# A change to a kernel

A Trainium2 kernel in Tile. Each change is traced through the code before it is run; then its result is given, and at the end why.

## The inputs

From the reference program:

~~~python
D_MODEL = 1024
BATCH = 1
SEQ = 512
DEPTH = 2
N_MIXERS = 2
N_GLA_LAYERS = (DEPTH + 1) // 2
N_ATTN_LAYERS = DEPTH // 2
GRID_W = 64
GLA_HEADS = 4
GLA_KEY_DIM = D_MODEL // 2
GLA_VAL_DIM = D_MODEL
GLA_DK = GLA_KEY_DIM // GLA_HEADS
GLA_DV = GLA_VAL_DIM // GLA_HEADS
GLA_GATE_RANK = 16
GLA_GATE_NORMALIZER = 16.0
GLA_CHUNK = 64
GLA_IN_DIM = 2 * GLA_KEY_DIM + 2 * GLA_VAL_DIM + 2 * GLA_GATE_RANK
ATTN_HEAD_DIM = 128
ATTN_Q_HEADS = D_MODEL // ATTN_HEAD_DIM
ATTN_KV_HEADS = 2
ATTN_GROUP = ATTN_Q_HEADS // ATTN_KV_HEADS
ATTN_QKV_DIM = (ATTN_Q_HEADS + 2 * ATTN_KV_HEADS) * ATTN_HEAD_DIM
QUERY_BLOCK = 128
ROPE_THETA = 10000.0
ROPE_PAIRS_PER_AXIS = ATTN_HEAD_DIM // 4
D_FF = 2816
CONV_WIDTH = 3
NORM_EPS = 1e-6
kernel_name = 'hybrid_gla_gqa2drope_convffn_encoder'
_drawn_inputs = setup_inputs
def setup_inputs(seed: int = 0) -> dict:
    key = jax.random.key(seed)
    ks = jax.random.split(key, 20)
    nrm = lambda k, shape, s: jax.random.normal(k, shape, jnp.float32) * s
    NG, NA = N_GLA_LAYERS, N_ATTN_LAYERS
    return {
        'x': nrm(ks[0], (BATCH, SEQ, D_MODEL), 1.0),
        'norm_mix': 1.0 + nrm(ks[1], (DEPTH, D_MODEL), 0.01),
        'norm_ffn': 1.0 + nrm(ks[2], (DEPTH, D_MODEL), 0.01),
        'gla_w_in': nrm(ks[3], (NG, D_MODEL, GLA_IN_DIM), D_MODEL ** -0.5),
        'gla_w_gate_up_f': nrm(ks[4], (NG, GLA_GATE_RANK, GLA_KEY_DIM), GLA_GATE_RANK ** -0.5),
        'gla_b_gate_f': nrm(ks[5], (NG, GLA_KEY_DIM), 0.1),
        'gla_w_gate_up_b': nrm(ks[6], (NG, GLA_GATE_RANK, GLA_KEY_DIM), GLA_GATE_RANK ** -0.5),
        'gla_b_gate_b': nrm(ks[7], (NG, GLA_KEY_DIM), 0.1),
        'gla_norm': 1.0 + nrm(ks[8], (NG, GLA_DV), 0.01),
        'gla_w_out': nrm(ks[9], (NG, GLA_VAL_DIM, D_MODEL), GLA_VAL_DIM ** -0.5),
        'attn_w_qkv': nrm(ks[10], (NA, D_MODEL, ATTN_QKV_DIM), D_MODEL ** -0.5),
        'attn_q_norm': 1.0 + nrm(ks[11], (NA, ATTN_HEAD_DIM), 0.01),
        'attn_k_norm': 1.0 + nrm(ks[12], (NA, ATTN_HEAD_DIM), 0.01),
        'attn_w_out': nrm(ks[13], (NA, ATTN_Q_HEADS * ATTN_HEAD_DIM, D_MODEL),
                          (ATTN_Q_HEADS * ATTN_HEAD_DIM) ** -0.5),
        'ffn_w_up': nrm(ks[14], (DEPTH, D_MODEL, 2 * D_FF), D_MODEL ** -0.5),
        'ffn_w_conv': nrm(ks[15], (DEPTH, CONV_WIDTH, 2 * D_FF), CONV_WIDTH ** -0.5),
        'ffn_b_conv': nrm(ks[16], (DEPTH, 2 * D_FF), 0.01),
        'ffn_w_down': nrm(ks[17], (DEPTH, D_FF, D_MODEL), D_FF ** -0.5),
    }
def setup_inputs(seed=0):
    import zlib
    import numpy as np
    out = dict(_drawn_inputs(seed))
    spreads = {}
    factors = {'norm_mix': 4.313,
     'norm_ffn': 5.795,
     'gla_b_gate_f': 2.853,
     'gla_b_gate_b': 2.903,
     'gla_norm': 8.0,
     'attn_q_norm': 38.552,
     'attn_k_norm': 45.035,
     'ffn_b_conv': 16.48}
    for name, (base, spread) in spreads.items():
        noise = np.random.default_rng([zlib.crc32(name.encode()), seed]).standard_normal(out[name].shape)
        drawn = base * np.exp(spread * noise) if base else spread * noise
        out[name] = __import__('jax').numpy.asarray(drawn.astype(out[name].dtype))
    for name, factor in factors.items():
        out[name] = (out[name] * factor).astype(out[name].dtype)
    return out
~~~

## The kernel

This version passes the check below. Parts that the changes do not touch are left out, as marked.

~~~python
import collections
from contextlib import ExitStack
import concourse.bass as bass
from concourse import mybir
from concourse._compat import with_exitstack
from concourse.masks import make_identity, make_lower_triangular
F32 = mybir.dt.float32
F32R = mybir.dt.float32r
U8 = mybir.dt.uint8
AF = mybir.ActivationFunctionType
ALU = mybir.AluOpType
P = 128
S = 512
D = 1024
KC = D // P
NT = S // P
EPS = 1e-6
GH, DK, DV = 4, 128, 256
CHUNK = 64
QH, HD = 8, 128
DFF = 2816
FC = DFF // P
SEG_BANKS = (("acc", "acc", "pt", "pt"), ("s", "s", "acc", "acc"), ("acc", "pt", "pt", "s"), ("s", "acc", "acc", "acc"))
GATE_STEPS, GATE_LAG = (1, 3, 5, 7, 10, 12, 15, 17), 2
LAGS = (5, 7)
Q_STEPS = {1: (0, (4,) * 4), 2: (4, (3, 3, 2, 2, 2, 2, 2)), 3: (11, (2,) * 8)}
Q_READY = {1: (4, (3, 3, 2, 1, 1, 0, 1)), 2: (11, (3, 2, 2, 1, 1, 1, 0, 1)), 3: (19, (3, 2, 2, 1, 1, 1, 0, 1))}
O_STEPS = (23, 25, 27, 29, 31, 32, 33, 34, 35, 36, 37, 38)
NQ, NPART = 4, 2
PLAIN = ([(c, k) for c in range(4) for k in range(16, 20)] + [(c, k) for c in range(4) for k in (20, 21)]
         + [(c, k) for c in range(4, 8) for k in range(16, 22)])
DOWN_AFTER = {9: 0, 17: 1}
PC_NORM = 0
PC_BG = PC_NORM + 32
PC_QK = PC_BG + 8
PC_N = PC_QK + 4
# ... lines 37 to 57 left out
):
    nc = tc.nc
    pe, act, dve, pool, sync = nc.tensor, nc.scalar, nc.vector, nc.gpsimd, nc.sync
    mm = pe.matmul
    cp = ctx.enter_context(tc.tile_pool(name="cp", bufs=1))
    sp = ctx.enter_context(tc.tile_pool(name="sp", bufs=1))
    pp = ctx.enter_context(tc.tile_pool(name="pp", bufs=1, space=bass.MemoryType.PSUM))
    uid = [0]
    def nm(s):
        uid[0] += 1
        return f"{s}{uid[0]}"
    PS = {"acc": 3, "s": 2, "pt": 2, "po": 1}
    def bank(tag, n):
        return pp.tile([P, S], F32, tag=tag, bufs=PS[tag], name=nm(n))
    def pair(tag, bufs, dt, n):
        return sp.tile([P, 2 * S], dt, tag=tag, bufs=bufs, name=nm(n))
    def big(dt, n):
        return pair("g", 22, dt, n)
    def tmp(tag, n, w=S):
        return sp.tile([P, w], F32, tag=tag, bufs={"u": 4, "t": 6, "sq": 3}[tag], name=nm(n))
    def tiny(w, n, tag="tiny"):
        return sp.tile([P, 8], F32, tag=tag, bufs={"tiny": 36, "tiny2": 4}[tag], name=nm(n))[:, :w]
    x = [cp.tile([P, S], F32, name=f"x{c}") for c in range(KC)]
    prm = cp.tile([P, PC_N], F32, name="prm")
    class Weights:
        def __init__(self):
            self.todo, self.made, self.raw, self.by_dma, self.pending = [], {}, {}, [], []
            self.sums, self.last, self.fine = {}, None, []
        def add(self, src, strips=None, pieces=2):
            for i in strips or range(src.shape[0]):
                self.todo += [(src, i, h) for h in range(pieces)]
                if pieces > 2:
                    self.sums[id(src), i] = {}
        def make(self, key):
            src, i, h = key
            if h == 0 and (id(src), i) not in self.raw:
                t = sp.tile([P, 4 * S], F32, tag="raw", bufs=2, name=nm("raw"))
# ... lines 95 to 111 left out
        def summed(self, raw, sums, h):
# ... lines 113 to 125 left out
            else:
# ... lines 127 to 129 left out
                hi, lo = (sp.tile([P, S], F32R, tag="sq", bufs=3, name=nm(n)) for n in ("wh4", "wl4"))
# ... lines 131 to 133 left out
            if h == 1:
                t = sp.tile([P, 4 * S], F32R, tag="ring", bufs=1, name=nm("ring"))
# ... lines 136 to 146 left out
        def flush(self):
            for lo, r in self.pending:
                pool.dma_start(lo.bitcast(F32), r, accum_op=ALU.add)
            self.pending = []
        def split(self, hi, lo, r, pieces, first):
            n = 2 * S // pieces
            for q in range(pieces):
                sl = slice(q * n, (q + 1) * n)
                if first and q == 0:
                    dve.tensor_copy(hi[:, sl], r[:, sl])
                else:
                    act.activation(hi[:, sl], r[:, sl], AF.Copy)
                dve.tensor_tensor(lo[:, sl], r[:, sl], hi[:, sl].bitcast(F32), ALU.subtract)
        def half(self, src, n, ahead=1):
            return self.piece(src, n // 2, n % 2, ahead)
        def piece(self, src, i, h, ahead):
            key = (id(src), i, h)
            self.flush()
            while key not in self.made:
                self.make(self.todo.pop(0))
            self.ahead(ahead - len(self.made) + 1)
            return self.made.pop(key)
        def ahead(self, n):
            while self.todo and n > 0:
                self.make(self.todo.pop(0))
                n -= 1
    W = Weights()
    up = [w_up[i] for i in range(2)]
    down_w = [w_down[i] for i in range(2)]
    def add_ffn(layer):
        first = 0
        for m, part in DOWN_AFTER.items():
            W.add(up[layer], range(first, m + 1))
            W.add(down_w[layer], range(part * NQ, (part + 1) * NQ), 4)
            at = len(W.todo) - 4 * NQ - 1
            W.todo[at : at + 2] = W.todo[at + 1], W.todo[at]
            first = m + 1
        W.add(up[layer], range(first, FC))
        W.add(down_w[layer], range(NPART * NQ, down_w[layer].shape[0]))
# ... lines 186 to 195 left out
    raw = [sp.tile([P, 4 * S], F32, tag="raw", bufs=2, name=f"first{i}") for i in range(2)]
# ... lines 197 to 203 left out
    identr = cp.tile([P, P], F32R, name="ident")
    dve.tensor_copy(identr, eye)
    ident = identr.bitcast(F32)
# ... lines 207 to 212 left out
    halfneg = cp.tile([P, 8], F32, name="halfneg")
    dve.tensor_copy(halfneg, warm[:, :8])
    ones = cp.tile([P, 1], F32, name="ones")
    dve.memset(ones, 1.0 / D)
    bd = cp.tile([P, 2], F32, name="bd")
    dve.memset(bd, 0.0)
    dve.memset(bd[0:64, 0:1], 1.0 / HD)
    dve.memset(bd[64:128, 1:2], 1.0 / HD)
    def rsqrt_eps(src, w, n, scale=None, tag="tiny"):
        t = tiny(w, n, tag)
        if scale is None:
            dve.tensor_scalar(t, src, EPS, None, ALU.add)
        else:
            dve.tensor_scalar(t, src, scale, EPS, ALU.mult, ALU.add)
        r = tiny(w, n, tag)
        pool.tensor_tensor(r, t, halfneg[:, :w], ALU.pow)
        return r
    def bcast_rows(cols):
        ps = bank("po", "bc")
        for j in range(NT):
            pe.transpose(ps[:, j * P : (j + 1) * P], cols[j], ident)
        return ps
    class Norm:
        def __init__(self, idx):
            self.idx = idx
            self.ss = None
            self.hl = [None] * KC
            self.done = 0
        def chunk(self, c, late=False):
            self.high(c)
            self.low(c)
            if not late:
                self.square(c)
        def weight(self, c):
            return prm[:, PC_NORM + self.idx * KC + c : PC_NORM + self.idx * KC + c + 1]
        def high(self, c):
            t = pair("xhl", 8, F32R, "xhl")
            act.activation(t[:, :S], x[c], AF.Copy, scale=self.weight(c))
            self.hl[c] = (t[:, :S], t[:, S:])
        def low(self, c):
            hi, lo = self.hl[c]
            dve.scalar_tensor_tensor(lo, x[c], self.weight(c), hi.bitcast(F32), ALU.mult, ALU.subtract)
        def square(self, c):
            q = tmp("sq", "sq")
            act.activation(q, x[c], AF.Square)
            if self.ss is None:
                self.ss = q
            else:
                dve.tensor_tensor(self.ss, self.ss, q, ALU.add)
            self.done += 1
        def tokens(self):
            assert self.done == KC
            ps = bank("po", "ms")
            for j in range(NT):
                mm(ps[:, j : j + 1], self.ss[:, j * P : (j + 1) * P], ones, start=True, stop=True)
            self.ms = ps[:, :NT]
            r = rsqrt_eps(self.ms, NT, "rtok")
            self.rtok = cp.tile([P, NT], F32, name=nm("rtok"))
            dve.tensor_copy(self.rtok, r)
        def rows(self):
            b = bcast_rows([self.rtok[:, j : j + 1].to_broadcast([P, P]) for j in range(NT)])
            self.R = sp.tile([P, S], F32, tag="R", bufs=1, name=nm("R"))
            dve.tensor_copy(self.R, b)
    def mm3(ps, wh, wl, mh, ml, start, stop):
        mm(ps, wh, mh, start=start, stop=False)
        mm(ps, wh, ml, start=False, stop=False)
        mm(ps, wl, mh, start=False, stop=stop)
    def feature_steps(wh, wl, hl, ps):
        for k in range(KC):
            sl = slice(k * P, (k + 1) * P)
            mm3(ps, wh[:, sl], wl[:, sl], *hl[k], k == 0, k == KC - 1)
            if k == 2:
                W.flush()
            yield
    def feature_tile(*a):
        for _ in feature_steps(*a):
            pass
    def token_steps(src, i0, hl, ps, width, per_half):
        for hf in range(KC // per_half):
            wh, wl = W.half(src, i0 + hf)
            late = src is w_vg and i0 > 0 and hf == 0
            for kk in range(per_half):
                todo = [(kk, j, i) for j in range(NT - late) for i in range(3)]
                if late and kk == 1:
                    todo += [(k, NT - 1, i) for k in range(2) for i in range(3)]
                if src is w_vg and i0 + hf * per_half + kk < 2:
                    todo.sort(key=lambda a: a[2])
                for a, j, i in todo:
                    k, sl = hf * per_half + a, slice(a * width, (a + 1) * width)
                    mm(ps[j][:, :width], hl[k][i == 2][:, j * P : (j + 1) * P], (wl if i == 1 else wh)[:, sl],
                       start=k == 0 and i == 0, stop=k == KC - 1 and i == 2)
                if kk == 1:
                    W.flush()
                yield
    def token_tiles(*a):
        for _ in token_steps(*a):
            pass
    def out_steps(src, hl, nxt):
        pss, ws = {}, {}
        def part(ng, ks):
            if ng not in pss:
                pss[ng] = [bank("s" if ng % 2 else "acc", "op") for _ in range(2)]
            for k in ks:
                hf, kk = divmod(k, 4)
                if (ng, hf) not in ws:
                    ws[ng, hf] = W.half(src, ng * 2 + hf)
                wh, wl = ws[ng, hf]
                for i, (wt, mv) in enumerate(((wh, hl[k][0]), (wh, hl[k][1]), (wl, hl[k][0]))):
                    for n in range(2):
                        sl = slice((kk * 2 + n) * P, (kk * 2 + n + 1) * P)
                        mm(pss[ng][n], wt[:, sl], mv, start=k == 0 and i == 0, stop=k == KC - 1 and i == 2)
                W.flush()
                yield
        def end(ng):
            for n in range(2):
                c = ng * 2 + n
                dve.tensor_tensor(x[c], x[c], pss[ng][n], ALU.add)
                nxt.chunk(c)
        yield from part(0, range(6))
        yield from part(1, range(6))
        for ng in range(2):
            yield from part(ng, (6, 7))
            end(ng)
        for ng in (2, 3):
            yield from part(ng, range(KC))
            end(ng)
    def gla(norm, nxt):
        norm.high(0)
        W.make(W.todo.pop(0))
        norm.low(0)
        for c in range(1, KC):
            norm.chunk(c, late=True)
        gc = big(F32, "gconst")
        mfull = gc[:, 0 : S + 1]
        gnw = gc[:, 640 : 640 + DV]
        v = [big(F32, "v") for _ in range(NT)]
        g = [big(F32, "g") for _ in range(NT)]
        def seg(i, between=None):
            ps = [bank(tag, "vg") for tag in SEG_BANKS[i]]
            for n, _ in enumerate(token_steps(w_vg, i * 4, norm.hl, ps, S, 2)):
                if between is not None:
                    between(n)
            return ps
        def seg_out(ps, dst, h):
            for j in range(NT):
                o = dst[j][:, h * S : (h + 1) * S]
                r = norm.rtok[:, j : j + 1]
                dve.tensor_scalar(o, ps[j], r, None, ALU.mult)
        ps = seg(0)
        for c in range(KC):
# ... lines 363 to 367 left out
        smask = cp.tile([P, P], U8, name="smask")
        tri = gc[:, 896 : 896 + P]
        make_lower_triangular(nc, tri, val=1.0, diag=False)
        dve.tensor_copy(smask, tri)
        cw = cp.tile([P, 2 * 2 * FC * 4], F32, name="cw")
        rraw = sp.tile([P, KC * 32], F32, tag="sq", bufs=3, name="rraw")
        sync.dma_start(rraw, w_r)
        rw = pair("wh", 3, F32R, "rw")
        rv = rraw.rearrange("p (k o c) -> p k o c", k=KC, o=1)
        rw4 = rw.rearrange("p (k o c) -> p k o c", k=KC, o=4)
        act.activation(rw4[:, :, 0:3, :], rv.to_broadcast([P, KC, 3, 32]), AF.Copy)
        dve.tensor_tensor(rw4[:, :, 3:4, :], rv, rw4[:, :, 0:1, :].bitcast(F32), ALU.subtract)
        graw = sp.tile([P, 4 * S], F32, tag="raw", bufs=2, name="graw")
        for i in range(4):
            sync.dma_start(graw[i * 32 : (i + 1) * 32, : 2 * S], w_gate)
        gst = big(F32R, "gst")
        act.activation(gst, graw[:, : 2 * S], AF.Copy)
        pool.tensor_tensor(gst[64:96, :], graw[64:96, : 2 * S], gst[64:96, :].bitcast(F32), ALU.subtract)
        rp = bank("acc", "rp")
        for k in range(KC):
            for i in range(2):
                mm(rp, rw[:, k * P : (k + 1) * P], norm.hl[k][i], start=k == 0 and i == 0, stop=k == KC - 1 and i == 1)
        norm.rows()
        rf = tmp("t", "rf")
        dve.tensor_tensor(rf, rp, norm.R, ALU.mult)
        rst = sp.tile([P, S], F32R, tag="t", bufs=6, name="rst")
        act.activation(rst, rf, AF.Copy)
        dve.tensor_tensor(rst[32:64, :], rf[32:64, :], rst[32:64, :].bitcast(F32), ALU.subtract)
        EK, FK = {}, {}
        act.preload_act_table_set("natural_log_exp_and_others")
        def gate(n):
            h, d = divmod(n, 2)
            z = bank("po", "z")
            col = (d * GH + h) * P
            mm(z, gst[:, col : col + P], rst, start=True, stop=True)
            b = prm[:, PC_BG + d * GH + h : PC_BG + d * GH + h + 1]
            a = tmp("u", "ga")
            act.activation(a, z, AF.Abs, bias=b)
            m = tmp("t", "gm")
            dve.tensor_scalar(m, z, b, 0.0, ALU.add, ALU.min)
            act.activation(a, a, AF.Exp, scale=-1.0)
            act.activation(a, a, AF.Ln, bias=1.0)
            dve.tensor_tensor(m, m, a, ALU.subtract)
            yield
            a3 = a.rearrange("p (s t) -> p s t", t=P)
            fk, t1 = tiny(4, "fk"), tiny(4, "t1")
            if d == 0:
                dve.tensor_tensor_scan(a, mfull[:, 0:S], m, 0.0, ALU.mult, ALU.add)
                first, second, halves = a[:, 63::P], a[:, 127::P], a3[:, :, :CHUNK]
                here, there = slice(0, 3), slice(1, 4)
            else:
                dve.tensor_tensor_scan(a[:, ::-1], mfull[:, 1 : S + 1][:, ::-1], m[:, ::-1], 0.0,
                                       ALU.mult, ALU.add)
                first, second, halves = a[:, 64::P], a[:, 0::P], a3[:, :, CHUNK:]
                here, there = slice(1, 4), slice(0, 3)
            dve.tensor_copy(t1, first)
            dve.tensor_tensor(fk[:, here], second[:, here], t1[:, there], ALU.add)
            dve.tensor_tensor(halves, halves, t1.rearrange("p (s o) -> p s o", o=1).to_broadcast([P, NT, CHUNK]),
                              ALU.subtract)
            e = big(F32, "ek")
            act.activation(e[:, :S], a, AF.Exp, scale=1.0 / 16)
            act.activation(e[:, S:], a, AF.Exp, scale=-1.0 / 16)
            act.activation(fk[:, here], fk[:, here], AF.Exp, scale=1.0 / 16)
            EK[h, d], FK[h, d] = e, fk
        gates = [gate(n) for n in range(2 * GH)]
        def beside(n):
            for lag in (GATE_LAG, 0):
                if n - lag in GATE_STEPS:
                    next(gates[GATE_STEPS.index(n - lag)], None)
        seg_out(seg(1, beside), v, 1)
        seg_out(seg(2, lambda n: beside(KC + n)), g, 0)
        seg_out(seg(3, lambda n: beside(2 * KC + n)), g, 1)
        oh = [None] * KC
        def proj(h):
            kqt = big(F32, "kq")
            tag = "acc" if h else "pt"
            psk = bank(tag, "k")
            feature_tile(*W.half(w_kq, 2 * h), norm.hl, psk)
            dve.tensor_tensor(kqt[:, S:], psk, norm.R, ALU.mult)
            psq = bank(tag, "q")
            feature_tile(*W.half(w_kq, 2 * h + 1), norm.hl, psq)
            dve.scalar_tensor_tensor(kqt[:, :S], psq, DK ** -0.5, norm.R, ALU.mult, ALU.mult)
            return kqt
        def core(h, kqt, then):
            ends = big(F32, "end")
            ends = [ends[:, :S], ends[:, S:]]
            for d in range(2):
                e, f = EK[h, d], ends[d]
                dve.tensor_tensor(e[:, S:], e[:, S:], kqt[:, S:], ALU.mult)
                dve.tensor_tensor(e[:, :S], e[:, :S], kqt[:, :S], ALU.mult)
                sup = slice(0, 3) if d == 0 else slice(1, 4)
                v3 = lambda t: t.rearrange("p (s t) -> p s t", t=P)[:, sup, :]
                pool.tensor_tensor(v3(f), v3(e[:, S:]), FK[h, d][:, sup].rearrange("p (s o) -> p s o", o=1)
                                   .to_broadcast([P, 3, P]), ALU.mult)
            orders, keys = ([0, 1, 2], [3, 2, 1]), []
            for d, order in enumerate(orders):
                kt = bank("pt", "kt")
                for i, s in enumerate(order):
                    pe.transpose(kt[:, i * P : (i + 1) * P], ends[d][:, s * P : (s + 1) * P], ident)
                kts = tmp("t", "kts")
                act.activation(kts[:, : 3 * P], kt[:, : 3 * P], AF.Copy)
                keys.append(kts)
            at = tmp("t", "at")
            banks = []
            for d in range(2):
                e = EK[h, d]
                b = bank("acc" if h == GH - 1 else "s", "in")
                for s in range(NT):
                    o = s * P
                    mm(b[:, o : o + P], e[:, S + o : S + o + P], e[:, o : o + P], start=True, stop=True)
                banks.append(b)
            act.activation(at, banks[0], AF.Copy)
            def upper():
                dve.copy_predicated(at3, msk, banks[1].rearrange("p (s c) -> p s c", c=P))
            at3 = at.rearrange("p (s c) -> p s c", c=P)
            msk = smask.rearrange("p (o c) -> p o c", o=1).to_broadcast([P, NT, P])
            st = {}
            hs = slice(h * DV, (h + 1) * DV)
            for d, order in enumerate(orders):
                kts = keys[d]
                sa = tmp("t", "sa")
                sb = tmp("t", "sb") if d == 0 else st["b"]
                st["b"] = sb
                step = 1 if d == 0 else -1
                kv = bank("acc", "kv")
                kv2 = bank("po", "kv2")
                place = [kv[:, :DV], kv[:, DV:], kv2[:, :DV]]
                slot = [sa[:, :DV], sa[:, DV:], sb[:, d * DV : (d + 1) * DV]]
                for i, s in enumerate(order):
                    mm(place[i], kts[:, i * P : (i + 1) * P], v[s][:, hs], start=True, stop=True)
                act.activation(slot[0], place[0], AF.Copy)
                for i in (1, 2):
                    last = dve.scalar_tensor_tensor(slot[i], slot[i - 1], FK[h, d][:, order[i] : order[i] + 1],
                                                    place[i], ALU.mult, ALU.add)
                for i, s in enumerate(order):
                    st[d, s + step] = slot[i]
                if d == 0:
                    with tc.issue_after(last.ins) if h == GH - 1 else ExitStack():
                        upper()
            if then is not None:
                then()
            oss = tiny(4, "oss")
            og = []
            for s in range(NT):
                if s % 2 == 0:
                    bo = bank("s", "o")
                po = bo[:, (s % 2) * DV : (s % 2 + 1) * DV]
                parts = [(at[:, s * P : (s + 1) * P], v[s][:, hs])]
                for d in range(2):
                    if (d, s) in st:
                        parts.append((EK[h, d][:, s * P : (s + 1) * P], st[d, s]))
                for i, (l, r) in enumerate(parts):
                    mm(po, l, r, start=i == 0, stop=i == len(parts) - 1)
                og.append(po)
            for s in range(NT):
                junk = tmp("sq", "junk", DV)
                act.activation(junk, og[s], AF.Square, accum_out=oss[:, s : s + 1])
            ors = rsqrt_eps(oss, NT, "ors", 1.0 / DV)
            for s in range(NT):
                dve.scalar_tensor_tensor(g[s][:, hs], og[s], ors[:, s : s + 1], g[s][:, hs], ALU.mult, ALU.mult)
        def tail(h):
            for c in (2 * h, 2 * h + 1):
                tp = bank("pt", "tp")
                for s in range(NT):
                    pe.transpose(tp[:, s * P : (s + 1) * P], g[s][:, c * P : (c + 1) * P], ident)
                t = pair("xhl", 8, F32R, "oT")
                act.activation(t[:, :S], tp, AF.Copy)
                dve.tensor_tensor(t[:, S:], tp, t[:, :S].bitcast(F32), ALU.subtract)
                oh[c] = (t[:, :S], t[:, S:])
        kqt = proj(0)
        for j in range(NT):
            act.activation(g[j], g[j], AF.Silu)
            pool.tensor_tensor(g[j].rearrange("p (h c) -> p h c", c=DV), g[j].rearrange("p (h c) -> p h c", c=DV),
                               gnw.rearrange("p (o c) -> p o c", o=1).to_broadcast([P, GH, DV]), ALU.mult)
        for h in range(GH):
            nxtk = proj(h + 1) if h + 1 < GH else None
            core(h, kqt, (lambda: tail(h - 1)) if h else None)
            kqt = nxtk
        sync.dma_start(cw, conv)
        osteps = out_steps(w_gout, oh, nxt)
        for _ in range(12):
            next(osteps)
        tail(GH - 1)
        for _ in osteps:
            pass
        return cw
    def ffn(layer, norm, cw, nxt):
        w_dn = down_w[layer]
        ahead = {(m + i // 2, i % 2): n for m in DOWN_AFTER for i, n in ((-1, 2), (0, 2), (1, 5))}
        plain = {}
        down = []
        quads = {}
        def act_up(m):
            res, pss = [], []
            for t in range(2):
                ps = bank("s" if t else "acc", "up")
                feature_tile(*W.half(up[layer], 2 * m + t, ahead.get((m, t), 1)), norm.hl, ps)
                pss.append(ps)
                if t == 0 and m in DOWN_AFTER:
                    down.append(down_part(DOWN_AFTER[m], m))
                    next(down[-1])
                if m == 0 and t == 0:
                    norm.tokens()
                elif m == 0:
                    norm.rows()
            for t in range(2):
                ps = pss[t]
                cc = ((layer * 2 + t) * FC + m) * 4
                w = lambda i: cw[:, cc + i : cc + i + 1]
                u = tmp("u", "u")
                dve.tensor_tensor(u, ps, norm.R, ALU.mult)
                y = tmp("t", "y")
                act.activation(y, u, AF.Identity, scale=w(1), bias=w(3))
                dve.scalar_tensor_tensor(y[:, 1:], u[:, : S - 1], w(0), y[:, 1:], ALU.mult, ALU.add)
                dve.scalar_tensor_tensor(y[:, : S - 1], u[:, 1:], w(2), y[:, : S - 1], ALU.mult, ALU.add)
                res.append(y)
            act.activation(res[1], res[1], AF.Silu)
            dve.tensor_tensor(res[0], res[0], res[1], ALU.mult)
            return res[0]
        H = S // 2
        def split(y, t, o=0, n=S):
            act.activation(t[:, o : o + n], y, AF.Copy)
            dve.tensor_tensor(t[:, S + o : S + o + n], y, t[:, o : o + n].bitcast(F32), ALU.subtract)
        def prepare(p, y1, y2):
            q = tmp("t", "q")
            b11, b12, b21, b22 = y1[:, :H], y1[:, H:], y2[:, :H], y2[:, H:]
            pool.tensor_tensor(q[:, :H], b22, b12, ALU.subtract)
            pool.tensor_tensor(b12, b11, b12, ALU.subtract)
            t = [big(F32R, "gu") for _ in range(3)]
            if p % 2 == 0:
                quads["half"] = big(F32R, "gu")
            t4 = quads["half"]
            split(y2, t[1])
            split(y1, t[0])
            dve.scalar_tensor_tensor(q[:, H:], b12, -1.0, b22, ALU.mult, ALU.subtract)
            split(q, t[2])
            dve.scalar_tensor_tensor(b21, q[:, H:], -1.0, b21, ALU.mult, ALU.subtract)
            o = (p % 2) * H
            split(b21, t4, o, H)
            half = lambda a, i: (a[:, i : i + H], a[:, S + i : S + i + H])
            quads[p] = {1: half(t[0], 0), 5: half(t[0], H), 2: half(t[1], 0), 3: half(t[1], H),
                        7: half(t[2], 0), 6: half(t[2], H), 4: half(t4, o)}
        PLACE = {1: (0, S), 7: (0, 0), 6: (1, S), 5: (1, 0), 2: (2, 0), 4: (2, S), 3: (3, 0)}
        def down_part(part, m):
            src = w_dn
            pairs = [quads.pop(part * NQ + i) for i in range(NQ)]
            st = [{} for _ in range(NQ)]
            pieces = {}
            def product(n, i, dst, start):
                h, o = PLACE[i]
                if (n, h) not in pieces:
                    pieces[n, h] = W.piece(src, part * NQ + n, h, 3)
                wh, wl = pieces[n, h]
                for j in range(NQ):
                    sl = slice(o + j * P, o + (j + 1) * P)
                    mh, ml = pairs[j][i]
                    for a, (w, m) in enumerate(((wh, mh), (wh, ml), (wl, mh))):
                        mm(dst, w[:, sl], m, start=start and j == 0 and a == 0, stop=j == NQ - 1 and a == 2,
                           skip_group_check=True)
                W.flush()
            def begin(n):
                r = st[n]
                r[1] = bank("acc", "r1")
                product(n, 1, r[1][:, :H], True)
                r[2] = bank("acc", "r2")
                act.activation(r[2][:, :H], r[1][:, :H], AF.Copy)
            begin(0)
            yield
            for n in range(NQ):
                r, c, d = st[n], x[2 * n], x[2 * n + 1]
                r1, r2 = r[1][:, :H], r[2][:, :H]
                product(n, 6, r2, False)
                r3 = bank("s", "r3")[:, :H]
                act.activation(r3, r2, AF.Copy)
                r4 = bank("pt", "r4")[:, :H]
                product(n, 7, r4, True)
                product(n, 2, r1, False)
                product(n, 5, r2, False)
                r5 = tmp("u", "r5", H)
                act.activation(r5, r2, AF.Copy)
                dve.tensor_tensor(c[:, :H], c[:, :H], r1, ALU.add)
                product(n, 4, r3, False)
                if n + 1 < NQ:
                    begin(n + 1)
                two = lambda a: a.rearrange("p (o t) -> p o t", t=H)
                dve.tensor_tensor(two(d), two(d), two(r4).to_broadcast([P, 2, H]), ALU.subtract)
                dve.tensor_tensor(d[:, H:], d[:, H:], r5, ALU.subtract)
                dve.tensor_tensor(d[:, :H], d[:, :H], r3, ALU.subtract)
                product(n, 3, r2, False)
                dve.tensor_tensor(c[:, H:], c[:, H:], r2, ALU.add)
                if n == 1 and m < 2 * NQ * NPART:
                    prepare(m // 2, *late)
        def end(c, ps):
            if nxt is not None or c < KC - 1:
                dve.tensor_tensor(x[c], x[c], ps, ALU.add)
                if nxt is not None:
                    nxt.chunk(c)
                else:
                    sync.dma_start(out[c * P : (c + 1) * P, :], x[c])
            else:
                for sl, queue in ((slice(0, S // 2), sync), (slice(S // 2, S), act)):
                    dve.tensor_tensor(x[c][:, sl], x[c][:, sl], ps[:, sl], ALU.add)
                    queue.dma_start(out[c * P : (c + 1) * P, sl], x[c][:, sl])
        last = late = None
        for m in range(FC):
            y = act_up(m)
            if m >= 2 * NQ * NPART:
                t = big(F32R, "gu")
                split(y, t)
                plain[m] = (t[:, :S], t[:, S:])
            elif m % 2 == 0:
                last = y
            elif m not in DOWN_AFTER:
                prepare(m // 2, last, y)
            if m in DOWN_AFTER:
                late = last, y
                for _ in down[-1]:
                    pass
        cur, open_ = None, {}
        for u, (c, k) in enumerate(PLAIN):
            if u % 8 == 0:
                cur = W.half(w_dn, NPART * NQ * 2 + u // 8)
            sl = slice((u % 8) * P, (u % 8 + 1) * P)
            if c not in open_:
                open_[c] = bank("s" if c == 3 else "acc", "dn")
            mm3(open_[c], cur[0][:, sl], cur[1][:, sl], *plain[k], k == 2 * NQ * NPART, k == FC - 1)
            if k == FC - 1:
                end(c, open_[c])
    def attention(norm, nxt):
        act.preload_act_table_set("natural_log_exp_and_others")
        cs = big(F32, "rope")
        sync.dma_start(cs, rope)
        cos, sin = cs[:, :S], cs[:, S:]
        eps = cp.tile([P, 2 * NT], F32, name="eps")
        eps = {1.0: eps[:, :NT], float(HD): eps[:, NT:]}
        by_block = lambda a: a.rearrange("p (j o) -> p j o", o=1).to_broadcast([P, NT, 2])
        by_two = lambda a: a.rearrange("p (j e) -> p j e", e=2)
        def scale_tok(sq, by, keep):
            ps = bank("pt", "hs")
            for j in range(NT):
                mm(ps[:, 2 * j : 2 * j + 2], sq[:, j * P : (j + 1) * P], bd, start=True, stop=True)
            t = tiny(8, "hs", "tiny2")
            dve.scalar_tensor_tensor(by_two(t), by_two(ps[:, :8]), by, by_block(eps[by]), ALU.mult, ALU.add)
            o = cp.tile([P, 8], F32, name=nm(keep))
            pool.tensor_tensor(o, t, halfneg, ALU.pow)
            return o
        def roped(i, wcol, by, keep, tag="acc"):
            pa, pb = bank(tag, "A"), bank(tag, "B")
            yield from feature_steps(*W.half(qk_order[i], 0), norm.hl, pa)
            yield from feature_steps(*W.half(qk_order[i], 1), norm.hl, pb)
            qa, qb = tmp("sq", "qa"), tmp("sq", "qb")
            act.activation(qa, pa, AF.Square)
            act.activation(qb, pb, AF.Square)
            dve.tensor_tensor(qa, qa, qb, ALU.add)
            yield
            wa, wb = prm[:, wcol : wcol + 1], prm[:, wcol + 1 : wcol + 2]
            t = [tmp("u", "rt") for _ in range(4)]
            rt = ((t[0], pa, wa, cos), (t[2], pa, wa, sin), (t[1], pb, wb, sin), (t[3], pb, wb, cos))
            def turned(n):
                dst, src, w, tab = rt[n]
                dve.scalar_tensor_tensor(dst, src, w, tab, ALU.mult, ALU.mult)
            turned(0)
            yield
# ... lines 731 to 738 left out
            yield
            res = big(F32, "ry")
            res = [res[:, :S], res[:, S:]]
            sub = dve if tag == "s" or keep == "ksc" else pool
            def head(e):
                r = slice(64 * e, 64 * e + 64)
                sub.tensor_tensor(res[e][0:64, :], t[0][r, :], t[1][r, :], ALU.subtract)
                pool.tensor_tensor(res[e][64:128, :], t[2][r, :], t[3][r, :], ALU.add)
                return res[e]
            return head, sc
        def split(y, tile_):
            act.activation(tile_[:, :S], y, AF.Copy)
            dve.tensor_tensor(tile_[:, S:], y, tile_[:, :S].bitcast(F32), ALU.subtract)
        def whole(gen):
            while True:
                try:
                    next(gen)
                except StopIteration as e:
                    return e.value
# ... lines 758 to 770 left out
        heads = {}
        def qpair(i, tag="acc"):
            head, sc = yield from roped(1 + i, PC_QK, float(HD), "qsc", tag)
            for e in range(2):
                y = head(e)
                yield
                t = big(F32R, "q")
                split(y, t)
                heads[2 * i + e] = (t, sc, e)
                yield
        def run(gen, n):
            for _ in range(n):
                next(gen)
# ... lines 784 to 809 left out
        oh = [None] * QH
# ... lines 811 to 824 left out
        def shares(h, j):
            p, sm, rc = probs[h, j]
            dve.reciprocal(rc, sm)
            dve.tensor_scalar(p, p, rc, None, ALU.mult)
            probs[h, j] = p
        ring = sp.tile([P, 4 * S], F32R, tag="ring", bufs=1, name=nm("ring"))
        def copy(h, j):
            n = (h * NT + j) % 5
            if n < 4:
                t = ring[:, n * S : (n + 1) * S]
            else:
                t = sp.tile([P, S], F32R, tag="t", bufs=6, name=nm("pr"))
            act.dma_start(t.bitcast(F32), probs[h, j])
            probs[h, j] = t
# ... lines 839 to 896 left out
def _layout(inputs):
# ... lines 898 to 918 left out
    col = np.tile(np.arange(64, dtype=np.float32), 8)
# ... lines 920 to 932 left out
    def outw(m):
        return con(ks(m).reshape(KC, P, 4, 2, P).transpose(2, 1, 0, 3, 4).reshape(4, P, 4 * S))
    a["w_gout"] = outw(i["gla_w_out"][0])
    w = i["attn_w_qkv"][0]
    def halves(m):
        n = m.shape[1] // 256
        t = m.reshape(KC, P, n, 2, 2, 64)
        return t.transpose(2, 1, 4, 0, 3, 5).reshape(n, P, 4 * S)
# ... lines 941 to 946 left out
    order = []
# ... lines 948 to 956 left out
def kernel(**inputs):
# ... lines 958 to 964 left out
    for name, a in _layout(inputs).items():
        arrays[f"in_{name}_dram"] = a
        args[name] = nc.dram_tensor(f"in_{name}_dram", a.shape, _mybir.dt.from_np(a.dtype), kind="ExternalInput").ap()
    args["out"] = nc.dram_tensor("out_0_dram", (D, S), _mybir.dt.from_np(_np.dtype("float32")), kind="ExternalOutput").ap()
# ... lines 969 to 973 left out
~~~

## The check

Each version is built for the chip and then run in the instruction-level simulator with its race detector on. The run must end, and the outputs must be finite and agree with the reference within bounds. A version can fail by a data race, a semaphore race, a deadlock, NaN or inf, wrong values, a read of memory that it has not written, or a refusal by the build. The simulator fills memory that was never written with NaN and refuses most reads of bytes that still belong to an earlier tile. Tile gives a tile its slot at its first write; tiles of one tag take their slots in the order in which the code first writes them, while other ready work may be reordered; a deadlock over slots is found when the kernel is built.

## Change 1, to the kernel above

~~~diff
--- before.py
+++ after.py
@@ -438,53 +438,75 @@
         seg_out(seg(2, lambda n: beside(KC + n)), g, 0)
         seg_out(seg(3, lambda n: beside(2 * KC + n)), g, 1)
         oh = [None] * KC
-        def proj(h):
+        def kproj(h):
             kqt = big(F32, "kq")
-            tag = "acc" if h else "pt"
-            psk = bank(tag, "k")
+            psk = bank("acc" if h else "pt", "k")
             feature_tile(*W.half(w_kq, 2 * h), norm.hl, psk)
             dve.tensor_tensor(kqt[:, S:], psk, norm.R, ALU.mult)
-            psq = bank(tag, "q")
+            return kqt
+        def qproj(h, kqt):
+            psq = bank("acc" if h else "pt", "q")
             feature_tile(*W.half(w_kq, 2 * h + 1), norm.hl, psq)
             dve.scalar_tensor_tensor(kqt[:, :S], psq, DK ** -0.5, norm.R, ALU.mult, ALU.mult)
-            return kqt
-        def core(h, kqt, then):
-            ends = big(F32, "end")
-            ends = [ends[:, :S], ends[:, S:]]
+        ORDERS = ([0, 1, 2], [3, 2, 1])
+        def f32r(tag, n):
+            return sp.tile([P, S], F32R, tag=tag, bufs={"u": 4, "t": 6}[tag], name=nm(n))
+        def keys(h, kqt):
+            ends, copies = big(F32, "end"), big(F32R, "endr")
             for d in range(2):
-                e, f = EK[h, d], ends[d]
+                e = EK[h, d]
+                f, r = ends[:, d * S : (d + 1) * S], copies[:, d * S : (d + 1) * S]
                 dve.tensor_tensor(e[:, S:], e[:, S:], kqt[:, S:], ALU.mult)
-                dve.tensor_tensor(e[:, :S], e[:, :S], kqt[:, :S], ALU.mult)
                 sup = slice(0, 3) if d == 0 else slice(1, 4)
                 v3 = lambda t: t.rearrange("p (s t) -> p s t", t=P)[:, sup, :]
-                pool.tensor_tensor(v3(f), v3(e[:, S:]), FK[h, d][:, sup].rearrange("p (s o) -> p s o", o=1)
-                                   .to_broadcast([P, 3, P]), ALU.mult)
-            orders, keys = ([0, 1, 2], [3, 2, 1]), []
-            for d, order in enumerate(orders):
-                kt = bank("pt", "kt")
-                for i, s in enumerate(order):
-                    pe.transpose(kt[:, i * P : (i + 1) * P], ends[d][:, s * P : (s + 1) * P], ident)
-                kts = tmp("t", "kts")
-                act.activation(kts[:, : 3 * P], kt[:, : 3 * P], AF.Copy)
-                keys.append(kts)
-            at = tmp("t", "at")
+                dve.tensor_tensor(v3(f), v3(e[:, S:]), FK[h, d][:, sup].rearrange("p (s o) -> p s o", o=1)
+                                  .to_broadcast([P, 3, P]), ALU.mult)
+                cols = slice(sup.start * P, sup.stop * P)
+                act.dma_start(r[:, cols].bitcast(F32), f[:, cols])
+            return copies
+        def inner(h, kqt, copies):
             banks = []
             for d in range(2):
                 e = EK[h, d]
+                dve.tensor_tensor(e[:, :S], e[:, :S], kqt[:, :S], ALU.mult)
                 b = bank("acc" if h == GH - 1 else "s", "in")
                 for s in range(NT):
                     o = s * P
                     mm(b[:, o : o + P], e[:, S + o : S + o + P], e[:, o : o + P], start=True, stop=True)
                 banks.append(b)
+            rows = []
+            for d, order in enumerate(ORDERS):
+                kt = bank("pt", "kt")
+                for i, s in enumerate(order):
+                    pe.transpose(kt[:, i * P : (i + 1) * P].bitcast(F32R),
+                                 copies[:, d * S + s * P : d * S + (s + 1) * P], identr)
+                hi, lo = f32r("t", "kth")[:, : 3 * P], f32r("u", "ktl")[:, : 3 * P]
+                act.activation(hi, kt[:, : 3 * P], AF.Copy)
+                dve.tensor_tensor(lo, kt[:, : 3 * P], hi.bitcast(F32), ALU.subtract)
+                rows.append((hi, lo))
+            at = tmp("t", "at")
             act.activation(at, banks[0], AF.Copy)
-            def upper():
-                dve.copy_predicated(at3, msk, banks[1].rearrange("p (s c) -> p s c", c=P))
             at3 = at.rearrange("p (s c) -> p s c", c=P)
             msk = smask.rearrange("p (o c) -> p o c", o=1).to_broadcast([P, NT, P])
+            dve.copy_predicated(at3, msk, banks[1].rearrange("p (s c) -> p s c", c=P))
+            hi, lo = f32r("u", "ath"), f32r("u", "atl")
+            act.activation(hi, at, AF.Copy)
+            dve.tensor_tensor(lo, at, hi.bitcast(F32), ALU.subtract)
+            return rows, (hi, lo)
+        def values(h):
+            t = sp.tile([P, 4 * S], F32R, tag="ring", bufs=1, name=nm("vr"))
+            for s in range(NT):
+                r = v[s][:, h * DV : (h + 1) * DV]
+                hi = t[:, s * DV : (s + 1) * DV]
+                act.activation(hi, r, AF.Copy)
+                dve.tensor_tensor(t[:, 2 * S + s * DV : 2 * S + (s + 1) * DV], r, hi.bitcast(F32), ALU.subtract)
+            return [(t[:, s * DV : (s + 1) * DV], t[:, 2 * S + s * DV : 2 * S + (s + 1) * DV]) for s in range(NT)]
+        gr = {}
+        def outer(h, rows, at, vs):
             st = {}
             hs = slice(h * DV, (h + 1) * DV)
-            for d, order in enumerate(orders):
-                kts = keys[d]
+            for d, order in enumerate(ORDERS):
+                kh, kl = rows[d]
                 sa = tmp("t", "sa")
                 sb = tmp("t", "sb") if d == 0 else st["b"]
                 st["b"] = sb
@@ -494,55 +516,64 @@
                 place = [kv[:, :DV], kv[:, DV:], kv2[:, :DV]]
                 slot = [sa[:, :DV], sa[:, DV:], sb[:, d * DV : (d + 1) * DV]]
                 for i, s in enumerate(order):
-                    mm(place[i], kts[:, i * P : (i + 1) * P], v[s][:, hs], start=True, stop=True)
+                    sl = slice(i * P, (i + 1) * P)
+                    mm3(place[i], kh[:, sl], kl[:, sl], *vs[s], True, True)
                 act.activation(slot[0], place[0], AF.Copy)
                 for i in (1, 2):
-                    last = dve.scalar_tensor_tensor(slot[i], slot[i - 1], FK[h, d][:, order[i] : order[i] + 1],
-                                                    place[i], ALU.mult, ALU.add)
+                    dve.scalar_tensor_tensor(slot[i], slot[i - 1], FK[h, d][:, order[i] : order[i] + 1],
+                                             place[i], ALU.mult, ALU.add)
                 for i, s in enumerate(order):
                     st[d, s + step] = slot[i]
-                if d == 0:
-                    with tc.issue_after(last.ins) if h == GH - 1 else ExitStack():
-                        upper()
-            if then is not None:
-                then()
-            oss = tiny(4, "oss")
             og = []
             for s in range(NT):
                 if s % 2 == 0:
                     bo = bank("s", "o")
-                po = bo[:, (s % 2) * DV : (s % 2 + 1) * DV]
-                parts = [(at[:, s * P : (s + 1) * P], v[s][:, hs])]
-                for d in range(2):
-                    if (d, s) in st:
-                        parts.append((EK[h, d][:, s * P : (s + 1) * P], st[d, s]))
+                og.append(bo[:, (s % 2) * DV : (s % 2 + 1) * DV])
+                sl = slice(s * P, (s + 1) * P)
+                for i, (l, r) in enumerate(((at[0], vs[s][0]), (at[0], vs[s][1]), (at[1], vs[s][0]))):
+                    mm(og[s], l[:, sl], r, start=s % 2 == 0 and i == 0, stop=False, skip_group_check=True)
+            oss = tiny(4, "oss")
+            for s in range(NT):
+                parts = [(EK[h, d][:, s * P : (s + 1) * P], st[d, s]) for d in range(2) if (d, s) in st]
                 for i, (l, r) in enumerate(parts):
-                    mm(po, l, r, start=i == 0, stop=i == len(parts) - 1)
-                og.append(po)
+                    mm(og[s], l, r, start=False, stop=i == len(parts) - 1, skip_group_check=True)
             for s in range(NT):
                 junk = tmp("sq", "junk", DV)
                 act.activation(junk, og[s], AF.Square, accum_out=oss[:, s : s + 1])
             ors = rsqrt_eps(oss, NT, "ors", 1.0 / DV)
+            gr[h] = big(F32R, "gr")
             for s in range(NT):
                 dve.scalar_tensor_tensor(g[s][:, hs], og[s], ors[:, s : s + 1], g[s][:, hs], ALU.mult, ALU.mult)
+                act.dma_start(gr[h][:, s * DV : (s + 1) * DV].bitcast(F32), g[s][:, hs])
         def tail(h):
-            for c in (2 * h, 2 * h + 1):
+            t3 = gr.pop(h)
+            for c in range(2):
                 tp = bank("pt", "tp")
                 for s in range(NT):
-                    pe.transpose(tp[:, s * P : (s + 1) * P], g[s][:, c * P : (c + 1) * P], ident)
-                t = pair("xhl", 8, F32R, "oT")
+                    pe.transpose(tp[:, s * P : (s + 1) * P].bitcast(F32R),
+                                 t3[:, s * DV + c * P : s * DV + (c + 1) * P], identr)
+                t = big(F32R, "oT") if h < 2 else pair("xhl", 8, F32R, "oT")
                 act.activation(t[:, :S], tp, AF.Copy)
                 dve.tensor_tensor(t[:, S:], tp, t[:, :S].bitcast(F32), ALU.subtract)
-                oh[c] = (t[:, :S], t[:, S:])
-        kqt = proj(0)
+                oh[2 * h + c] = (t[:, :S], t[:, S:])
+        kqt = kproj(0)
+        copies = keys(0, kqt)
         for j in range(NT):
             act.activation(g[j], g[j], AF.Silu)
             pool.tensor_tensor(g[j].rearrange("p (h c) -> p h c", c=DV), g[j].rearrange("p (h c) -> p h c", c=DV),
                                gnw.rearrange("p (o c) -> p o c", o=1).to_broadcast([P, GH, DV]), ALU.mult)
+        qproj(0, kqt)
         for h in range(GH):
-            nxtk = proj(h + 1) if h + 1 < GH else None
-            core(h, kqt, (lambda: tail(h - 1)) if h else None)
-            kqt = nxtk
+            rows, at = inner(h, kqt, copies)
+            if h + 1 < GH:
+                kqt = kproj(h + 1)
+                copies = keys(h + 1, kqt)
+            vs = values(h)
+            if h:
+                tail(h - 1)
+            outer(h, rows, at, vs)
+            if h + 1 < GH:
+                qproj(h + 1, kqt)
         sync.dma_start(cw, conv)
         osteps = out_steps(w_gout, oh, nxt)
         for _ in range(12):
~~~

### Trace

1. The diff, hunk by hunk.
- `proj` becomes `kproj` (one "kq" tile of tag g, one bank) and `qproj` (one bank).
- `keys` replaces the front of `core`: new tiles "end" and "endr" (tag g, 22 slots), FK product moved from Pool to DVE, and two ACT-queue DMAs into "endr".
- `inner` holds the q product, score matmuls, F32R transposes, hi/lo key rows (tags t and u), mask, and hi/lo scores (tag u).
- `values` adds a hi/lo copy of v in tag "ring" (1 slot).
- `outer` uses `mm3` for the states, and the output groups share a bank with one `start`. It adds "gr" (tag g), filled by four DMAs.
- `tail` transposes from "gr"; for h < 2 its result goes to tag g instead of "xhl".
- The driver loop is reordered.

2. Weight order. `kproj(h)` asks for half `2 * h` and `qproj(h)` for `2 * h + 1`. The loop calls kproj 0, qproj 0, kproj 1, qproj 1, up to qproj 3, so the halves are 0 to 7 in sequence. `W.piece` pops them as before, and `feature_steps` still flushes at `k == 2`. `gout` halves follow. The order is unchanged.

3. Are both halves of kqt written before they are read? `keys` reads `kqt[:, S:]`, which `kproj` writes one line earlier. `inner` reads `kqt[:, :S]`. For h=0, `qproj(0, kqt)` precedes the loop. For h=1, `qproj(h + 1, kqt)` ends trip 0. The variable is rebound to head h+1 only after `inner(h, kqt, copies)`. `copies` is rebound at the same place. Closed.

4. Does the copied region cover the transposes? For d=0, `sup` is 0:3 and columns 0:384 are computed and copied; the transposes read s = 0, 1, 2. For d=1, `sup` is 1:4, giving columns 512+128 to 512+512; reads are s = 3, 2, 1. FK was filled over `here`, the same slices. No uncopied column is read.

5. Tag g in code order, against 22 slots. Before the loop: gconst 1, v 4, g 4, EK 8 = 17, with gst finished after the gates. kq0, end0 and endr0 bring 20. gconst ends at the gnw product, end0 at its DMAs, kq0 and endr0 in `inner(0)`: 16. Trip 0 adds kq1, end1, endr1 (19), drops end1 (18), adds gr0 (19), then EK of head 0 ends (17). Trip 1: `inner` drops two (15), three are added (18), end2 drops (17), tail(0) adds two oT (19), gr0 drops (18), gr1 makes 19, EK ends (17). Trip 2 repeats with two more oT and two fewer EK: peak 19. Trip 3 adds only gr3. The peak of 20 fits.

6. Tag u has 4 slots and t has 6. `inner` takes ktl twice, ath and atl: exactly 4 in u, all dead at the end of `outer(h)`, before the next `inner`. In t: kth twice and at, then sa, sb, sa: 6 even without crediting the release of at, which ends at its split. The gate tiles ga, gm and rf, rst were last read earlier. No later allocation is needed to free an earlier one. "ring": `values(h+1)` comes after every read of `vs` in `outer(h)`, and its size 4*S matches the tile already under this tag. The other printed use in `Weights` is the summed path, for pieces above 2, reached only in the feed-forward down part.

7. xhl, 8 slots, held by norm.hl until `qproj(3)`. tail(0) and tail(1) now use tag g. tail(2) runs in trip 3, after `qproj(3)`, so xhl is free. Then four oT tiles plus eight chunks of `nxt` are wanted in `out_steps`. Could chunk 4 in `end(2)` stall against oh[4], read by part 3? Part 3 needs "s" banks, freed by the `x[c]` adds, and these do not wait on `nxt.chunk`. Its weights do not either, so the matmuls can pass the stalled write; the demand is lower than with eight oT tiles in xhl. Closed.

8. PSUM slots. Trip 0: two "s" for scores, two "pt" for kt, one "acc" k, then kv (acc) and kv2 (po) twice, then two "s" for o, then one "acc" q. Score banks end at the `at` copy and `copy_predicated`, before o. Trip 3 uses two "acc" for scores, then one acc at a time. `osteps` then takes two acc and two s; the o banks end at the g products, already written in code. tail(3) has pt free. part(0) with k up to 5 needs oh[0..5], written by tail(0..2). Closed.

9. Accumulation in the o banks. s=0, i=0 has `start=True`, clearing the written bits of the whole 2 KiB bank on all four quadrants and setting columns 0:256. s=1 has `start=False`: columns 256:512 have clear bits, so its first product overwrites and the next two add. The Trainium skill's PSUM page states this idiom, with disjoint columns. s=2 starts the second bank likewise. The EK products then add with `start=False`. st has keys d=0: 1, 2, 3 and d=1: 2, 1, 0, so every s has at least one part and a `stop`. The earlier scheme opened and closed a group per half; here both halves are open together but only one start exists. Could PE take s=1 before the start? Both write one bank of one tile, where Tile keeps two TensorE instructions in queue order, and the starting matmul comes first in code. Closed.

10. State matmuls: `mm3(place[i], kh, kl, *vs[s], True, True)` matches `(ps, wh, wl, mh, ml, start, stop)`. place[0] closes before place[1] clears the bits of the bank; only bits clear, not data. `sl` is by i, and transposes were placed by i; the value index is s = order[i]. Right.

11. Operand legality. FK product on DVE: all SBUF, partition 0. `lo` subtractions have one PSUM input each. Pool touches no PSUM. Transposes take F32R input and `identr`, with the output bitcast to F32R, the input dtype, which is what the PSUM page says a transpose writes. Does the F32R path round? The DMA carries full fp32 bits into the F32R tile; rounding before the hi/lo split would cost precision. `copy` in attention fills F32R tiles by the same bitcast DMA, but the code consuming them is among the lines left out, so this stays a residual risk. A moved transpose that passes bits through gives full precision, and the 3-term products keep hi*lo terms.

12. Ordering of the new DMAs. `act.dma_start` reads f and g after DVE writes; PE reads copies and gr after the DMAs. Tile tracks these tiles and generates all semaphores; the bitcast and slices stay within the tracked tile. gr slices `s * DV` cover 0:1024, and tail reads `s * DV + c * P`, inside them. The DMAs of a tile are separate transfers to disjoint columns. No unordered pair appears.

13. `upper()` and its `issue_after` edge are gone; `copy_predicated` now directly follows the ACT copy of the whole `at`, so data dependence orders it, and the split follows. `values` writes hi at `s * DV` and lo at `2 * S + s * DV`, ending at 2048 = 4 * S. `ExitStack` being unused there does no harm.

14. Weighing: slots, banks, indices and written bits all close. The riskiest new access is the F32R transpose of DMA-filled "endr" and "gr"; the line that covers the bytes of "endr" is `act.dma_start(r[:, cols].bitcast(F32), f[:, cols])`. The residual risks are a build refusal of that operand form or a rounding there. The forecast is that it passes.

Verdict before the run: it passes the check (chance of passing: 82 in 100).

### Result

The version passed the check.

## Why change 1 passed

A near version deadlocked:

~~~text
DeadlockException: Deadlock detected!
Tile oT212_1249 (needed by I-1250, InstActivation from kernel.py::556) is waiting for a slot of tag 'xhl' of pool 'sp' (bufs=8); all of that tag's slots are held by xhl10_137, xhl11_140, xhl12_143, xhl13_146, xhl4_119, xhl7_128, xhl8_131, xhl9_134.
Tile vr290_1604 (needed by I-1605, InstActivation from kernel.py::501) is waiting for a slot of tag 'ring' of pool 'sp' (bufs=1); all of that tag's slots are held by vr253_1439.
Tile kt238_1377 (needed by I-1378, InstMatmult from kernel.py::481) is waiting for a slot of tag 'pt' of pool 'pp' (bufs=2); all of that tag's slots are held by tp211_1244, tp213_1252.
[cut]
~~~

From that version to this one:

~~~diff
--- before.py
+++ after.py
@@ -553,5 +553,5 @@
                     pe.transpose(tp[:, s * P : (s + 1) * P].bitcast(F32R),
                                  t3[:, s * DV + c * P : s * DV + (c + 1) * P], identr)
-                t = pair("xhl", 8, F32R, "oT")
+                t = big(F32R, "oT") if h < 2 else pair("xhl", 8, F32R, "oT")
                 act.activation(t[:, :S], tp, AF.Copy)
                 dve.tensor_tensor(t[:, S:], tp, t[:, :S].bitcast(F32), ALU.subtract)
~~~

All eight "xhl" slots hold `norm.hl` until its last reader, `qproj(3)`, at the end of trip 2. `tail(0)` and `tail(1)` are called earlier. The line that keeps this safe is `t = big(F32R, "oT") if h < 2 else pair("xhl", 8, F32R, "oT")`. Of the `tail` calls only `tail(2)` and `tail(3)` still ask for "xhl", both after `qproj(3)`. The early four take tag "g", whose count peaks at 20 of 22.

The near version used "xhl" for every head. Its message shows oT212 waiting while eight xhl tiles hold the tag, and kt238 waiting for "pt", held by tp211 and tp213. Those tp banks cannot end until the oT writes read them.

The list is cut, so the rest is likely: `outer(2)` needs rows from kt238, and its `kv` comes before `qproj(3)`'s bank in tag "acc". First writes of one tag follow code order, so the last reader of xhl waits behind the tile that waits for xhl. vr290 waiting on vr253 fits a stalled `outer(2)`.

In the kernel before the change, `proj(3)` stood ahead of `core(2)`'s transposes, which protected the same "xhl" request. The slot rule is the check's; the held slots are the message's.

The trace in hindsight. The forecast was right. Step 7 decided it: "tail(2) runs in trip 3, after `qproj(3)`, so xhl is free" is the boundary that `h < 2` follows. It did not trace what `tail(0)` in "xhl" would have closed through "pt" and "acc". Step 5's counts recompute to 20, 16, 19 and 17, within 22.

Two details are false, and neither bears on the result. Step 1 calls "end" a new tile, though `core` already made it with `ends = big(F32, "end")`. Step 11 gives every `lo` subtraction one PSUM input, but those in `values` and of `at` read only SBUF. Step 14 named the F32R transposes of "endr" and "gr" as riskiest, while the near run points at the "xhl" slots. The result settles that doubt for build and simulator only; rounding on the chip is not run. Step 6 rested partly on left-out `summed` lines, and step 11 left the precedent for DMA-filled F32R tiles open.

To carry over. When a change moves a projection behind work that needs another tag's banks, find the last reader of every tile holding a full tag. Check that no earlier-written request for that tag must finish before that reader can get its own bank.
